# A change to a kernel

A Trainium2 kernel in Tile. Each change is traced through the code before it is run; then its result is given, and at the end why.

## The reference

~~~python
import jax, jax.numpy as jnp
from jax import lax
import numpy as np
D_MODEL = 1024
BATCH = 1
SEQ = 1024
DEPTH = 2
N_MIXERS = 2
N_A_LAYERS = (DEPTH + 1) // 2
N_B_LAYERS = DEPTH // 2
HGRN_EXPAND = 128
HGRN_HEADS = D_MODEL // HGRN_EXPAND
HGRN_HEAD_K = HGRN_EXPAND
HGRN_HEAD_V = D_MODEL // HGRN_HEADS
HGRN_CHUNK = 32
CONV_WIDTH = 31
D_FF = 4 * D_MODEL
DEEPNORM_ALPHA = (2.0 * DEPTH) ** 0.25
DEEPNORM_BETA = (8.0 * DEPTH) ** -0.25
LN_EPS = 1e-5
RMS_EPS = 1e-6
GATE_EPS = 1e-6
kernel_name = "hgrn2_conformer_interleaved_deepnorm"
def layer_norm(x, g, b):
    x32 = x.astype(jnp.float32)
    mu = jnp.mean(x32, axis=-1, keepdims=True)
    var = jnp.mean(jnp.square(x32 - mu), axis=-1, keepdims=True)
    y = (x32 - mu) * lax.rsqrt(var + LN_EPS) * g.astype(jnp.float32) + b.astype(jnp.float32)
    return y.astype(x.dtype)
def chunkwise_gated_recurrence(q, k, v, b):
    C = q.shape[-2]
    causal = jnp.tril(jnp.ones((C, C), dtype=bool))[:, :, None]
    def step(S, inp):
        qc, kc, vc, bc = inp
        diff = bc[..., :, None, :] - bc[..., None, :, :]
        decay = jnp.where(causal, jnp.exp(jnp.where(causal, diff, 0.0)), 0.0)
        scores = jnp.einsum('bhtd,bhsd,bhtsd->bhts', qc, kc, decay)
        o = (jnp.einsum('bhts,bhsv->bhtv', scores, vc)
             + jnp.einsum('bhtd,bhdv->bhtv', qc * jnp.exp(bc), S))
        b_last = bc[..., -1:, :]
        S = (jnp.exp(b_last)[..., 0, :, None] * S
             + jnp.einsum('bhsd,bhsv->bhdv', kc * jnp.exp(b_last - bc), vc))
        return S, o
    S0 = jnp.zeros(q.shape[1:3] + (q.shape[-1], v.shape[-1]), jnp.float32)
    _, o = lax.scan(step, S0, (q, k, v, b))
    return o
def hgrn2_mixer(h, w_in, lb, norm_g, w_out):
    B_, S_, D = h.shape
    H, dk, dv, C = HGRN_HEADS, HGRN_HEAD_K, HGRN_HEAD_V, HGRN_CHUNK
    nC = S_ // C
    proj = h @ w_in
    q, fz, v, g = jnp.split(proj, 4, axis=-1)
    q = jax.nn.silu(q.astype(jnp.float32))
    lb32 = lb.astype(jnp.float32)
    f = lb32 + (1.0 - lb32) * jax.nn.sigmoid(fz.astype(jnp.float32))
    log_f = jnp.log(jnp.maximum(f, GATE_EPS))
    k = 1.0 - f
    def to_chunks(t, d):
        return t.astype(jnp.float32).reshape(B_, nC, C, H, d).transpose(1, 0, 3, 2, 4)
    qc, kc, vc = to_chunks(q, dk), to_chunks(k, dk), to_chunks(v, dv)
    bc = jnp.cumsum(to_chunks(log_f, dk), axis=-2)
    o = chunkwise_gated_recurrence(qc, kc, vc, bc)
    o = o.transpose(1, 0, 3, 2, 4).reshape(B_, S_, H, dv)
    o = o * lax.rsqrt(jnp.mean(jnp.square(o), axis=-1, keepdims=True) + RMS_EPS)
    o = o * norm_g.astype(jnp.float32).reshape(H, dv)
    o = o.reshape(B_, S_, D) * jax.nn.silu(g.astype(jnp.float32))
    return o.astype(h.dtype) @ w_out
def conformer_conv_mixer(h, w_pw1, b_pw1, w_dw, b_dw, ln_g, ln_b, w_pw2, b_pw2):
    u = h @ w_pw1 + b_pw1
    a, gate = jnp.split(u, 2, axis=-1)
    u = a * jax.nn.sigmoid(gate)
    u = lax.conv_general_dilated(
        u, w_dw[:, None, :].astype(u.dtype), window_strides=(1,), padding=[(CONV_WIDTH - 1, 0)],
        dimension_numbers=('NWC', 'WIO', 'NWC'), feature_group_count=D_MODEL) + b_dw
    u = jax.nn.silu(layer_norm(u, ln_g, ln_b))
    return u @ w_pw2 + b_pw2
def setup_inputs(seed: int = 0) -> dict:
    key = jax.random.key(seed)
    ks = jax.random.split(key, 20)
    D, F, K = D_MODEL, D_FF, CONV_WIDTH
    beta = DEEPNORM_BETA
    def nrm(k, shape, scale):
        return jax.random.normal(k, shape, jnp.float32) * scale
    x = nrm(ks[0], (BATCH, SEQ, D), 1.0)
    ln_mix_g = 1.0 + nrm(ks[1], (DEPTH, D), 0.02)
    ln_mix_b = nrm(ks[2], (DEPTH, D), 0.02)
    ln_ffn_g = 1.0 + nrm(ks[3], (DEPTH, D), 0.02)
    ln_ffn_b = nrm(ks[4], (DEPTH, D), 0.02)
    ffn_w1 = nrm(ks[5], (DEPTH, D, F), D ** -0.5 * beta)
    ffn_w2 = nrm(ks[6], (DEPTH, F, D), F ** -0.5 * beta)
    col_scale = jnp.concatenate([jnp.ones((2 * D,), jnp.float32), jnp.full((D,), beta, jnp.float32),
                                 jnp.ones((D,), jnp.float32)])
    a_w_in = nrm(ks[7], (N_A_LAYERS, D, 4 * D), D ** -0.5) * col_scale
    a_lb_logits = nrm(ks[8], (N_A_LAYERS, D), 0.5)
    a_norm_g = 1.0 + nrm(ks[9], (N_A_LAYERS, D), 0.02)
    a_w_out = nrm(ks[10], (N_A_LAYERS, D, D), D ** -0.5 * beta)
    b_w_pw1 = nrm(ks[11], (N_B_LAYERS, D, 2 * D), D ** -0.5)
    b_b_pw1 = nrm(ks[12], (N_B_LAYERS, 2 * D), 0.02)
    b_w_dw = nrm(ks[13], (N_B_LAYERS, K, D), K ** -0.5)
    b_b_dw = nrm(ks[14], (N_B_LAYERS, D), 0.02)
    b_ln_g = 1.0 + nrm(ks[15], (N_B_LAYERS, D), 0.02)
    b_ln_b = nrm(ks[16], (N_B_LAYERS, D), 0.02)
    b_w_pw2 = nrm(ks[17], (N_B_LAYERS, D, D), D ** -0.5 * beta)
    b_b_pw2 = nrm(ks[18], (N_B_LAYERS, D), 0.02)
    return {"x": x, "ln_mix_g": ln_mix_g, "ln_mix_b": ln_mix_b, "ln_ffn_g": ln_ffn_g, "ln_ffn_b": ln_ffn_b,
            "ffn_w1": ffn_w1, "ffn_w2": ffn_w2,
            "a_w_in": a_w_in, "a_lb_logits": a_lb_logits, "a_norm_g": a_norm_g, "a_w_out": a_w_out,
            "b_w_pw1": b_w_pw1, "b_b_pw1": b_b_pw1, "b_w_dw": b_w_dw, "b_b_dw": b_b_dw,
            "b_ln_g": b_ln_g, "b_ln_b": b_ln_b, "b_w_pw2": b_w_pw2, "b_b_pw2": b_b_pw2}
def reference(x, ln_mix_g, ln_mix_b, ln_ffn_g, ln_ffn_b, ffn_w1, ffn_w2,
              a_w_in, a_lb_logits, a_norm_g, a_w_out,
              b_w_pw1, b_b_pw1, b_w_dw, b_b_dw, b_ln_g, b_ln_b, b_w_pw2, b_b_pw2):
    lb_soft = jax.nn.softmax(a_lb_logits.astype(jnp.float32), axis=0)
    lb_all = jnp.cumsum(lb_soft, axis=0) - lb_soft[0]
    for i in range(DEPTH):
        j = i // N_MIXERS
        if i % N_MIXERS == 0:
            mix = hgrn2_mixer(x, a_w_in[j], lb_all[j], a_norm_g[j], a_w_out[j])
        else:
            mix = conformer_conv_mixer(x, b_w_pw1[j], b_b_pw1[j], b_w_dw[j], b_b_dw[j],
                                       b_ln_g[j], b_ln_b[j], b_w_pw2[j], b_b_pw2[j])
        x = layer_norm(DEEPNORM_ALPHA * x + mix, ln_mix_g[i], ln_mix_b[i])
        ff = jnp.square(jax.nn.relu(x @ ffn_w1[i])) @ ffn_w2[i]
        x = layer_norm(DEEPNORM_ALPHA * x + ff, ln_ffn_g[i], ln_ffn_b[i])
    return x
_drawn_inputs = setup_inputs
def setup_inputs(seed=0):
    import zlib
    import numpy as np
    out = dict(_drawn_inputs(seed))
    spreads = {}
    factors = {'a_norm_g': 8.0,
     'b_b_pw1': 8.0,
     'b_b_dw': 7.133,
     'b_ln_g': 8.0,
     'b_ln_b': 8.0,
     'b_b_pw2': 4.16}
    for name, (base, spread) in spreads.items():
        noise = np.random.default_rng([zlib.crc32(name.encode()), seed]).standard_normal(out[name].shape)
        drawn = base * np.exp(spread * noise) if base else spread * noise
        out[name] = __import__('jax').numpy.asarray(drawn.astype(out[name].dtype))
    for name, factor in factors.items():
        out[name] = (out[name] * factor).astype(out[name].dtype)
    return out
~~~

## The kernel

This version passes the check below. Parts that the changes do not touch are left out, as marked.

~~~python
from contextlib import ExitStack
from math import prod
import concourse.bass as bass
import concourse.tile as tile
from concourse import mybir
from concourse.masks import make_identity
F32 = mybir.dt.float32
F32R = mybir.dt.float32r
I32 = mybir.dt.int32
AF = mybir.ActivationFunctionType
ALU = mybir.AluOpType
PSUM = bass.MemoryType.PSUM
P = 128
# ... lines 14 to 16 left out
H = 8
HT = 512
NTB = HT // P
TAPS = 31
PAD = TAPS - 1
NFC = 8
ALPHA = 4.0 ** 0.25
LN_EPS = 1e-5
RMS_EPS = 1e-6
GATE_EPS = 1e-6
QSCALE = 2.0**-30
# ... lines 28 to 34 stand in the diff
class Ring:
    def __init__(self, views):
        self.views, self.at = list(views), 0
    def __call__(self):
        self.at += 1
        return self.views[(self.at - 1) % len(self.views)]
class Slots:
    def __init__(self, nc, vector, slots, raws=None, spare=None, rate=0, when=()):
        self.nc, self.vector, self.slots, self.raws = nc, vector, slots, raws
        self.queue, self.todo, self.behind = [], [], []
        self.spare, self.rate, self.when, self.made = spare, rate, when, 0
    def plan(self, aps):
        self.todo.extend(aps)
    def split(self, slot, raw, c=slice(None)):
        self.nc.scalar.copy(out=slot[:, 0, c], in_=raw[:, c])
        self.vector.tensor_tensor(out=slot[:, 1, c], in0=raw[:, c], in1=slot[:, 0, c].bitcast(F32), op=ALU.subtract)
    def load(self, pieces=1):
        src, slot = self.todo.pop(0), self.slots()
        self.queue.append(slot)
        if isinstance(src, tuple):
            for i in range(2):
                self.nc.sync.dma_start(out=slot[:, i].bitcast(F32), in_=src[i])
            yield
            return
        raw = self.raws() if self.raws else slot[:, 1].bitcast(F32)
        if self.behind:
            self.nc.gpsimd.tensor_copy(out=raw[:, :1], in_=self.behind.pop())
        step = 1024 // pieces
        for i in range(pieces):
            c = slice(i * step, (i + 1) * step)
            self.nc.sync.dma_start(out=raw[:, c], in_=src[:, c])
            self.split(slot, raw, c)
            yield
        self.count(slot)
    def count(self, slot):
        if self.spare:
            self.made += 1
            if self.made in self.when and self.made * self.rate // 8 > (self.made - 1) * self.rate // 8:
                self.spare(slot[:, 1, :1].bitcast(F32))
    def ahead(self, n):
        while self.todo and len(self.queue) < n:
            for _ in self.load():
                pass
    def take(self, n=1):
        self.ahead(n)
        got, self.queue = self.queue[:n], self.queue[n:]
        return got
class Forms(Slots):
    def __init__(self, nc, vector, slots, raws, sums, spare=None, rate=0, when=()):
        super().__init__(nc, vector, slots, raws, spare, rate, when)
        self.sums = sums
    def form(self, raw):
        slot = self.slots()
        self.split(slot, raw)
        self.queue.append(slot)
        self.count(slot)
    def add(self, x, y, out=None):
# ... lines 92 to 94 left out
    def unit(self, aps, skip=0):
# ... lines 96 to 99 left out
        for x in a[skip:2]:
            self.form(x)
            yield
        s1 = self.add(a[2], a[3])
        s2 = self.add(s1, a[0])
        self.form(s2)
        yield
        self.form(s1)
        yield
        s2 = self.add(s2, a[1], s2)
        self.form(self.add(a[0], a[2], a[2]))
        yield
        self.form(s2)
        yield
        self.form(a[3])
        yield
    def ahead(self, n):
        while self.todo and len(self.queue) < n:
            units = self.todo[0]
            if isinstance(units[0], tuple):
                units = self.todo[0] = [self.unit(*u) for u in units]
# ... lines 121 to 148 stand in the diff
    def __getattr__(self, name):
        op = getattr(self.engine, name)
        def timed(*args, **kw):
            self.clock[0] += self.cost(name, args, kw)
            return op(*args, **kw)
        return timed
WAIT = object()
class Background:
    def __init__(self):
        self.jobs, self.pooled, self.chores = [], [], []
        self.pe, self.dve, self.pool, self.margin, self.hold = [0.0], [0.0], [0.0], 0.0, False
    def pump(self):
        now = self.pe[0] - self.margin
        while True:
            busy = False
            for jobs, clock in ((self.pooled, self.pool), (self.jobs, self.dve)):
                if jobs and clock[0] < now and not (self.hold and clock is self.pool):
                    busy |= self.step(jobs)
# ... lines 167 to 171 left out
    def step(jobs):
        at = next(jobs[0], jobs)
# ... lines 174 to 177 left out
        for jobs in (self.pooled, self.jobs):
# ... lines 179 to 183 left out
    def done(self):
# ... lines 185 to 194 left out
def body(ctx, tc, d, out):
    nc = tc.nc
    cst = ctx.enter_context(tc.tile_pool(name="cst", bufs=1))
    stat = ctx.enter_context(tc.tile_pool(name="stat", bufs=4))
    dram = ctx.enter_context(tc.tile_pool(name="dram", bufs=1, space=bass.MemoryType.DRAM))
    space = ctx.enter_context(tc.tile_pool(name="space", bufs=1)).ring(KBYTES * 1024)
    banks = ctx.enter_context(tc.tile_pool(name="ps", bufs=1, space=PSUM)).tile([P, 8, HT], F32, name="ps")
    edge = [0]
    def view(kb, shape, dt=F32, name="t"):
        at, top = int(kb * 1024), KBYTES * 1024
        if at < edge[0]:
            if edge[0] < top:
                space.tile([P, (top - edge[0]) // 4], F32, name="gap")
            edge[0] = 0
        if at > edge[0]:
            space.tile([P, (at - edge[0]) // 4], F32, name="gap")
        edge[0] = at + (prod(shape) + 7) // 8 * 32
        return space.tile([P, *shape], dt, name=name)
    def ring(kbs, shape, name, dt=F32):
        return Ring([view(kb, shape, dt, name) for kb in kbs])
    def run(kb, n, size):
        return [kb + i * size for i in range(n)]
    def slots(kbs, name):
        return ring(kbs, (2, 1024), name, F32R)
    def raws(kbs, name="raw"):
        return ring(kbs, (1024,), name)
    def bank(ids):
        return Ring([banks[:, i] for i in ids])
    class Room:
        def __init__(self, parts, want):
            self.rings = {}
            parts = [list(p) for p in parts]
            for name, (shape, n, *dt) in sorted(want.items(), key=lambda w: -prod(w[1][0])):
                kb, at = (prod(shape) + 7) // 8 / 32, []
                for _ in range(n):
                    part = next(p for p in parts if p[1] - p[0] >= kb)
                    at.append(part[0])
                    part[0] += kb
                self.rings[name] = ring(at, shape, name, *dt)
        def __call__(self, name):
            return self.rings[name]()
# ... lines 236 to 239 left out
    rings = {"mm": bank((0, 1, 2)), "aux": bank((3, 4))}
# ... lines 241 to 244 left out
    def product(ps, parts, start=True):
# ... lines 246 to 266 left out
    def half_x(kb, name):
        return view(kb, (2, KB, HT), F32R, name)
    order = ExitStack()
    order.enter_context(tc.manual_schedule(engines={mybir.EngineType.PE, mybir.EngineType.Pool, mybir.EngineType.SP}))
    par = cst.tile([P, NPAR], F32, name="par")
    ident = cst.tile([P, P], F32, name="ident")
    wide_t, rows = (HT,), (NTB, P)
    XF, VS, VO = {}, {}, {}
    x00, x10, x01, x11, t6 = [view(kb, (4, HT), F32, "xr") for kb in run(112, 5, 8)]
    a0, a1, a2, a3, s7 = [view(kb, (2, 1024), F32, "vr") for kb in run(152, 5, 8)]
    vd = [[dram.tile([P, NTB, HT], F32, name=f"vd{m}{n}") for n in range(2)] for m in range(2)]
    ticks, waiting = [0], []
    def later(n, job):
        if n:
            waiting.append((ticks[0] + n, job))
        else:
            job()
    def tick(n=1):
        for _ in range(n):
            ticks[0] += 1
# ... lines 287 to 306 stand in the diff
    def form_x(i):
        XF[i] = view({1: 0, 2: 16, 6: 32, 5: 48, 7: 64, 3: 80, 4: 96}[i], (2, 4, HT), F32R, f"xf{i}")
    def form_v(i):
        at = {1: (80, 88), 2: (96, 104), 5: (192, 200), 6: (208, 80), 7: (192, 200), 3: (208, 184), 4: (192, 200)}[i]
        VS[i] = [view(kb, (2, 1024), F32R, "vw") for kb in at]
    def outs_v(i):
        VO[i] = [view({1: 64, 6: 144, 5: 112, 4: 136}[i] + 2 * t, wide_t, F32, "vo") for t in range(NTB)]
    def cut_x(i, raw, ks=range(4)):
        if i not in XF:
            form_x(i)
        for k in ks:
            cut(XF[i][:, 0, k], XF[i][:, 1, k], raw[:, k])
    def cut_v(i, raw):
        form_v(i)
        for j in range(2):
            cut(VS[i][j][:, 0], VS[i][j][:, 1], raw[:, j])
    def load_x(raw, n, k0):
        for k in (0, 2):
            nc.sync.dma_start(out=raw[:, k : k + 2], in_=d["xT"][n, :, k0 + k : k0 + k + 2, :])
    def load_v(raw, m, i0):
        for j in range(2):
            nc.sync.dma_start(out=raw[:, j], in_=d["wv"][2 * m + i0 // 2, j])
    def v_form(i):
        return [[(two(XF[i], k, slice(t * P, (t + 1) * P)), two(VS[i][k // 2], slice((k % 2) * HT, (k % 2 + 1) * HT))) for k in range(4)] for t in range(NTB)]
    def v_out(i, t):
        ps = banks[:, 4 + t] if i in (2, 5, 3) else banks[:, t]
        o = VO[{1: 1, 2: 1, 6: 6, 3: 6, 5: 5, 7: 5, 4: 4}[i]][t]
        if i in (1, 6, 5):
            nc.scalar.copy(out=o, in_=ps)
            return
        if i == 4:
            nc.scalar.activation(o, ps, AF.Copy, scale=-1.0)
        elif i == 7:
            vector.scalar_tensor_tensor(out=o, in0=o, scalar=-1.0, in1=ps, op0=ALU.mult, op1=ALU.subtract)
        else:
# ... lines 342 to 355 stand in the diff
    load_x(x10, 0, 4)
    load_v(a1, 0, 2)
    form_x(1)
    form_v(1)
    outs_v(1)
    for k in range(4):
        c = slice((k % 2) * HT, (k % 2 + 1) * HT)
        cut(XF[1][:, 0, k], XF[1][:, 1, k], x00[:, k])
        cut(VS[1][k // 2][:, 0, c], VS[1][k // 2][:, 1, c], a0[:, k // 2, c])
    products([banks[:, t] for t in range(NTB)], v_form(1))
    load_x(x01, 1, 0)
    load_v(a2, 1, 0)
# ... lines 368 to 377 stand in the diff
    qs = cst.tile([P, 1], F32, name="qs")
# ... lines 379 to 454 stand in the diff
    count = {"at": 0}
    qk, gates, vts = {}, {}, {}
    def mul(o, a, b):
        vector.tensor_tensor(out=o, in0=a, in1=b, op=ALU.mult)
    def cutout(t, at, dims):
        return bass.AP(tensor=t.tensor, offset=t.offset + at, ap=[t.ap[0], *dims])
# ... lines 461 to 467 stand in the diff
        Q, K = B[:, 0], B[:, 1]
        vt = vts.pop(2 * h + half)
        load_values(2 * h + half + 1)
        F = p1("f")
        vector.tensor_scalar(out=F, in0=K, scalar1=GATE_EPS, scalar2=None, op0=ALU.max)
        nc.scalar.activation(K, K, AF.Identity, bias=qs, scale=-QSCALE)
        mul(Q, Q, F)
        T = p1("T")
        totals = {1: F}
        at = 0
        for n in (2, 4, 8, 16, 32, 64, 128):
            totals[n] = T[:, at : at + HT // n]
            at += HT // n
# ... lines 481 to 494 left out
        rt, kd = p1("rt"), p1("kd")
# ... lines 496 to 527 left out
        kt = p1("kt")
# ... lines 529 to 531 left out
        state = carry.pop(h) if half else None
        for c in range(NTB):
# ... lines 534 to 539 left out
            if half == 0 or c < NTB - 1:
# ... lines 541 to 547 left out
                state = new
# ... lines 549 to 554 left out
        sq = p1("sq")
# ... lines 556 to 567 left out
        on = p1("u" if h == H - 1 else "on")
# ... lines 569 to 602 left out
    def pair_product(p, i, f, st):
        kind, j = PAIRS[p]
        ps = banks[:, st["banks"]["a" if i == 2 else "b" if i in (5, 3) else "z"]]
        for k in range(4):
# ... lines 607 to 611 left out
            if k < 3:
                slot()
        if i in (1, 6, 5):
            if i == 5:
                gate_some(True)
            st[i] = p1("t")
            nc.scalar.copy(out=st[i], in_=ps)
        elif i == 2:
            vector.tensor_tensor(out=st[1], in0=st[1], in1=ps, op=ALU.add)
            settled(kind, j, 0, 0, st[1])
        elif i == 7:
            vector.scalar_tensor_tensor(out=st[5], in0=st[5], scalar=-1.0, in1=ps, op0=ALU.mult, op1=ALU.subtract)
            settled(kind, j, 1, 1, st[5])
        elif i == 3:
            vector.tensor_tensor(out=st[6], in0=st[6], in1=ps, op=ALU.add)
            settled(kind, j, 0, 1, st[6])
# ... lines 628 to 640 stand in the diff
        one[2] += 1
        if next(one[1], one) is one:
            done.add(one[0])
            active.remove(one)
        return True
    def slot():
        tick()
        pace[0] += pace[1]
        while pace[0] >= 1:
            pace[0] = pace[0] - 1 if step() else 0.0
    def gate_out(h, half):
        u, g = p1("u"), gates.pop((h, half))
        nc.sync.dma_start(out=u, in_=od[h][half])
        def rest():
            mul(u, u, g)
            nc.sync.dma_start(out=zd[half][:, h, :], in_=u)
            stored.add((h, half))
        pending.append(rest)
        later(6, lambda: pending and pending[0] is rest and pending.pop(0)())
    pending, stored = [], set()
    def gate_some(force=False):
        for h, half in sorted(gates):
# ... lines 663 to 684 left out
    def tail(i):
# ... lines 686 to 692 left out
        elif i == 7:
            wb.ahead(3)
            back.append(ring(run(64, 8, 2), wide_t, "back"))
            assert len(stored) == 2 * H - 4
            gated(0, range(H - 2))
        elif i == 3:
            for half in range(2):
                u, g = back[0](), gates.pop((H - 2, half))
                nc.sync.dma_start(out=u, in_=od[H - 2][half])
                mul(u, u, g)
                into(half, H - 2, u)
        elif i == 4:
            wb.ahead(4)
            last_head(0)
            wa_raw.append(raws((80, 84)))
            wa.ahead(4)
    def last_head(half):
        assert (H - 1, half) in done
        u, g = lastly[half], gates.pop((H - 1, half))
# ... lines 712 to 738 stand in the diff
        pace[1] = 240 / 308 if p else 0.0
        for i in ORDER:
            if kind == "q" and i == 2:
                while any(a[0][0] <= j - 3 for a in active) or recs and recs[0][0] <= j - 3:
# ... lines 743 to 750 stand in the diff
        if kind == "q":
            recs += [(j, 0), (j, 1)]
    ws = [wb.take(4), wa.take(4)]
    early_out = ((0, 0), (1, 0), (2, 0))
    for (t, n), ps in zip(early_out, (banks[:, i] for i in range(3))):
# ... lines 756 to 764 left out
    gated(1, range(H - 2))
    last_head(1)
    tick(100)
    assert not waiting and not pending
    order.close()
    def split(hi, lo, ps, scale=None):
        if scale is None:
            nc.scalar.copy(out=hi, in_=ps)
            vector.tensor_tensor(out=lo, in0=ps, in1=hi.bitcast(F32), op=ALU.subtract)
        else:
            nc.scalar.activation(hi, ps, AF.Copy, scale=scale)
            vector.scalar_tensor_tensor(out=lo, in0=ps, scalar=scale, in1=hi.bitcast(F32), op0=ALU.mult, op1=ALU.subtract)
# ... lines 777 to 784 left out
    def rstd_of(bs):
        mv = stat.tile([P, 5], F32, tag="mv", name="mv")
# ... lines 787 to 790 left out
    def moments(yt):
# ... lines 792 to 794 left out
        mv = rstd_of(bs)
# ... lines 796 to 799 left out
        m = stat.tile([P, 5], F32, tag="mv", name="mv")
# ... lines 801 to 824 left out
    def blocks(name, layer, c):
# ... lines 826 to 839 left out
    for half in range(2):
# ... lines 841 to 851 left out
    def x1_form(t, i, src=None, k=0):
# ... lines 853 to 862 left out
    for half in range(2):
# ... lines 864 to 880 left out
    class Up:
        def __init__(self):
            self.zs, self.ws = bank((0, 1, 2, 5)), bank((6, 7))
            self.c = ring(run(56, 4, 2), wide_t, "c")
            self.hr = ring(run(168, 2, 8), (2, 2, HT), "hr")
            self.t = ring(run(184, 4, 2), (2, 256), "ht")
            self.of = {}
# ... lines 888 to 896 left out
        def form(self, c, i, f, copies=None, late=False):
            u = self.of.setdefault(c, {})
            for q in range(2):
                parts = [(two(f, slice((q * 4 + k) * P, (q * 4 + k + 1) * P)), two(xf[i], k)) for k in range(4)]
                if i == 1:
                    u["z", q] = self.zs()
                if i in (2, 5):
                    u["w", q] = self.ws()
                ps = u["w" if i in (2, 5, 3) else "z", q]
                product(ps, parts, i in (1, 2, 5))
                if i in (1, 6, 5):
                    t = u[i, q] = (copies or self.c)()
                    nc.scalar.copy(out=t, in_=ps)
                elif i == 4:
                    self.put(u["h", q], 1, 0, self.c(), ps, -1.0)
                else:
                    t = u[{2: 1, 7: 5, 3: 6}[i], q]
                    vector.tensor_tensor(out=t, in0=t, in1=ps, op=ALU.add)
                    if i == 2:
                        if not late:
                            self.first(u, q)
                        continue
                    m, n, scale = {7: (1, 1, -1.0), 3: (0, 1, 1.0)}[i]
                    self.put(u["h", q], m, n, t, t, scale)
            if i == 4:
                for q in range(2):
                    b = [[u["h", q][:, k, :, n * 256 : (n + 1) * 256] for n in range(2)] for k in range(2)]
                    t = {i: self.t() for i in (5, 6, 7, 4)}
                    forms_of(b, lambda i: t[i])
                    for i, src in ((1, b[0][0]), (2, b[1][0]), (3, b[1][1]), *t.items()):
                        store(0, c, i, q, src)
                del self.of[c]
    def up_half(layer, c, half, w, st, xt):
# ... lines 930 to 933 left out
        for j in range(4):
# ... lines 935 to 940 left out
            at = slice(j % 2 * 4 + j // 2, j % 2 * 4 + j // 2 + 3, 2)
            nc.scalar.activation(mine[:, at], r.rearrange("p (a n) -> p a n", a=2), AF.Square)
        if half == 0:
            nc.sync.dma_start(out=ha[c].rearrange("p (a n) -> p a n", n=256), in_=hr)
            return
        b = [[hr[:, k * 4 + n * 2 : k * 4 + n * 2 + 2] for n in range(2)] for k in range(2)]
        t = {i: st["t"]() for i in (5, 6, 7, 4)}
# ... lines 948 to 957 stand in the diff
        place = {1: (0, 0, ALU.add), 2: (0, 0, ALU.add), 6: (0, 1, ALU.add), 5: (1, 1, ALU.subtract), 7: (1, 1, ALU.subtract)}
        place.update({3: (0, 1, ALU.add), 4: (1, 0, ALU.subtract)})
        def one(gi, i, f, h, start=False):
            half, tb = divmod(gi, 2)
            def tok(q):
                return slice(q * HT + half * 256 + tb * P, q * HT + half * 256 + (tb + 1) * P)
            parts = [(two(hp, tok(q)), two(fp, slice(q * HT, (q + 1) * HT))) for fp, hp in zip(f, h) for q in range(2)]
            product((w if i in (2, 5, 3) else z)[gi], parts, start)
        def into(gi, i):
            half, tb = divmod(gi, 2)
            m, n, op = place[i]
            yv, ps = y[half][:, n * 2 + tb, m * HT : (m + 1) * HT], (w if i in (2, 5, 3) else z)[gi]
            if i in (1, 6, 5, 4):
                vector.scalar_tensor_tensor(out=yv, in0=yv, scalar=ALPHA, in1=ps, op0=ALU.mult, op1=op)
            else:
                vector.tensor_tensor(out=yv, in0=yv, in1=ps, op=op)
        for i in ORDER:
            for c in range(NFC if i != 4 else 2):
                f, h = fw.take(), fh.take()
# ... lines 977 to 984 left out
            if i == 3:
                rings["aux"] = bank((4, 5))
                rows = [lambda gi=gi: after(gi // 2, 2 + gi % 2) for gi in range(4)]
# ... lines 988 to 1005 left out
    def spare(after):
        if not hold:
            return
        slot, raw = hold
# ... lines 1010 to 1018 left out
        if ahead:
            name, at = ahead.pop(0)
# ... lines 1021 to 1024 left out
    fw = Forms(nc, vector, slots((144, 152, 48, 112, 120), "fw"), raws(run(192, 4, 4)), raws(run(160, 2, 4), "sum"), spare, 3, range(44))
    fw.todo = [[(blocks("w1q", 0, c), 2 if c < 2 else 0)] for c in range(NFC)]
    up = Up()
    def x1_late(t):
        turn(y[1][:, t, :], xf[3], t, 4, 4)
        tt[t].update(forms_of(yb[t], lambda i: t7s(), (7,)))
# ... lines 1031 to 1035 left out
    up.form(0, 1, early[0].take(1)[0])
    up.form(0, 2, early[1].take(1)[0], late=True)
    up.form(1, 1, early[1].take(1)[0], ring((208, 210), wide_t, "c1"))
    fw.ahead(1)
    up.form(1, 2, early[2].take(1)[0], late=True)
    up.settle(0)
    fw.ahead(3)
    up.ws = bank((6, 7, 3, 4))
    for c in range(NFC):
        for i in ORDER[2 if c < 2 else 0 :]:
            (f,) = fw.take(1)
            fw.ahead(3)
# ... lines 1048 to 1058 stand in the diff
        for half in range(2):
            for t in range(NTB):
                nc.gpsimd.tensor_copy(out=y[half][:, t, :1], in_=after)
                nc.sync.dma_start(out=y[half][:, t, :], in_=kept[half][t])
    xa, xb = half_x(64, "xa"), half_x(112, "xb")
    x2T, sT, x3T = [xa, xb], [xa, xb], [xa, None]
    def to_conv(half, t):
        def normed():
            if half == 0 and t % 2:
                norm(y[half][:, t, :], g, b)
            else:
                act_norm(y[half][:, t, :], g, b, (wa if half else fw).raws(), x2T[0][:, 1, KB - 1, 2 * P - 1 : 2 * P].bitcast(F32) if half else None)
# ... lines 1071 to 1073 left out
        else:
            bg.chores.append(normed)
        bg.chores.append(lambda: turn(y[half][:, t, :], x2T[half], t, 0, KB))
    wa = Slots(nc, vector, slots([192, 200, 208, 96, 104, 176], "wa"), raws(run(20, 3, 4)))
    steps = [(w[:-1], int(w[-1])) for w in SEQ.split()]
# ... lines 1079 to 1098 left out
    def pointwise(half, j):
# ... lines 1100 to 1116 left out
        sums = {}
# ... lines 1118 to 1138 left out
    def convolve(half, j, u, sums, other):
# ... lines 1140 to 1166 left out
        late.append(back)
    def normalise(half):
        for job in conv[KB * half : KB * half + KB]:
            bg.flush(job)
        while late:
            late.pop(0)()
        mv = stat.tile([P, NTB, 5], F32, tag="mv4", name="mv", bufs=2)
        for t in range(NTB):
            vector.bn_aggr(mv[:, t, 0:2], cs[half][:, t])
        vector.tensor_scalar(out=mv[:, :, 2:3], in0=mv[:, :, 1:2], scalar1=LN_EPS, scalar2=None, op0=ALU.add)
# ... lines 1177 to 1182 stand in the diff
                cv = ct[half][:, t, n * HT : (n + 1) * HT]
                if n == 0 and t % 2:
                    vector.tensor_scalar(out=cv, in0=cv, scalar1=mv[:, t, 3:4], scalar2=mv[:, t, 4:5], op0=ALU.mult, op1=ALU.add)
                else:
                    nc.scalar.activation(cv, cv, AF.Identity, bias=mv[:, t, 4:5], scale=mv[:, t, 3:4])
    def finish(half):
        st = sT[half]
        def one(j):
            pt = rings["aux"]()
# ... lines 1192 to 1195 left out
            gj, bj = par[:, CLG + j : CLG + j + 1], par[:, CLB + j : CLB + j + 1]
            nc.scalar.activation(sg, pt, AF.Sigmoid, bias=bj, scale=gj)
            nc.scalar.activation(z, pt, AF.Identity, bias=bj, scale=gj)
            vector.tensor_tensor(out=z, in0=z, in1=sg, op=ALU.mult)
            split(st[:, 0, j, :], st[:, 1, j, :], z)
# ... lines 1201 to 1226 left out
    for op, i in steps:
        if op + str(i) in ("P10", "S0", "S1", "UA0", "UB0"):
            bg.done()
# ... lines 1230 to 1236 left out
        elif op == "N":
            normalise(i)
        elif op == "F":
            finish(i)
        elif op == "S":
            second(i)
        elif op == "UA":
            up_half(1, i, 0, wa, stA, x3T[0])
        else:
            if i == 0:
# ... lines 1247 to 1253 stand in the diff
                fh.ahead(2)
            up_half(1, i, 1, wa, stB, x3T[1])
    y = ct
    g, b = gain(120, "ln_ffn", 1)
    junk = view(8, (1024,), F32, "junk")
    def last_norm(half, t):
        yt, r0 = y[half][:, t, :], half * HT + t * P
        if (half, t) not in ((1, 0), (1, 1)):
# ... lines 1262 to 1265 left out
        def end():
            for n in range(2):
                c = slice(n * HT, (n + 1) * HT)
                vector.scalar_tensor_tensor(out=yt[:, c], in0=yt[:, c], scalar=mu, in1=g[:, c], op0=ALU.subtract, op1=ALU.mult)
                vector.scalar_tensor_tensor(out=yt[:, c], in0=yt[:, c], scalar=rs, in1=b[:, c], op0=ALU.mult, op1=ALU.add)
                nc.sync.dma_start(out=out[r0 : r0 + P, c], in_=yt[:, c])
        return end
    down_all(y, fw, fh, last_norm)
def _layout(inputs):
# ... lines 1275 to 1294 left out
    w2 = i["ffn_w2"].reshape(2, NFC, 2, 2, P, 2, HT)
# ... lines 1296 to 1315 left out
def kernel(**inputs):
# ... lines 1317 to 1320 left out
    for name, a in _layout(inputs).items():
        arrays[f"in_{name}_dram"] = a
        aps[name] = nc.dram_tensor(f"in_{name}_dram", a.shape, mybir.dt.from_np(a.dtype), kind="ExternalInput").ap()
# ... lines 1324 to 1328 left out
~~~

## The check

Each version is built for the chip and then run in the instruction-level simulator with its race detector on. The run must end, and the outputs must be finite and agree with the reference within bounds. A version can fail by a data race, a semaphore race, a deadlock, NaN or inf, wrong values, a read of memory that it has not written, or a refusal by the build. The simulator fills memory that was never written with NaN and refuses most reads of bytes that still belong to an earlier tile. Tile gives a tile its slot at its first write; tiles of one tag take their slots in the order in which the code first writes them, while other ready work may be reordered; a deadlock over slots is found when the kernel is built.

## Change 1, to the kernel above

~~~diff
--- before.py
+++ after.py
@@ -28,7 +28,7 @@
 NRM, LB, BPW1, BDW, CLG, CLB, TAP = 0, 8, 16, 32, 40, 48, 56
 NPAR = TAP + KB * TAPS
 KBYTES = 220
-PAIRS = [("q", 0), ("q", 1), ("q", 2), ("g", 0), ("q", 3), ("q", 4), ("g", 1), ("q", 5), ("q", 6), ("g", 2), ("q", 7), ("g", 3)]
+PAIRS = [("q", 0), ("q", 1), ("q", 2), ("q", 3), ("g", 0), ("q", 4), ("q", 5), ("g", 1), ("q", 6), ("q", 7), ("g", 2), ("g", 3)]
 NPOOL = 12
 SEQ = "P00 P01 P02 P03 P04 P05 P06 P07 P10 P11 P12 P13 N0 P14 F0 P15 S0 P16 P17 UA0 UA1 UA2 UA3 UA4 N1 UA5 F1 UA6 S1 UA7 UB0 UB1 UB2 UB3 UB4 UB5 UB6 UB7"
 ORDER = (1, 2, 6, 5, 7, 3, 4)
@@ -121,28 +121,6 @@
             if all([next(u, units) is None for u in units]):
                 continue
             self.todo.pop(0)
-class Blocks(Slots):
-    def __init__(self, blocks, *rest):
-        super().__init__(*rest)
-        self.blocks = blocks
-    def load(self, pieces=1):
-        (i, c), slot = self.todo.pop(0), self.slots()
-        self.queue.append(slot)
-        w, pair = self.blocks[c]
-        srcs = {1: (w[0], w[2]), 2: (w[1], w[3]), 6: (pair[0], w[3]), 5: (w[2], w[3]), 7: (pair[0],), 3: (pair[0], pair[1]), 4: (w[3],)}[i]
-        got = [self.raws() for _ in srcs]
-        for raw, src in zip(got, srcs):
-            self.nc.sync.dma_start(out=raw, in_=src)
-        if i in (1, 2):
-            self.split(slot, got[0])
-            self.vector.tensor_tensor(out=got[1], in0=got[1], in1=got[0], op=ALU.add)
-            self.nc.sync.dma_start(out=pair[i - 1], in_=got[1])
-        else:
-            if len(got) > 1:
-                self.vector.tensor_tensor(out=got[0], in0=got[0], in1=got[1], op=ALU.add)
-            self.split(slot, got[0])
-        yield
-        self.count(slot)
 class Clocked:
     def __init__(self, engine, clock, cost):
         self.engine, self.clock, self.cost = engine, clock, cost
@@ -287,20 +265,29 @@
             for at, job in [w for w in waiting if w[0] <= ticks[0]]:
                 waiting.remove((at, job))
                 job()
-    def pair_sums(t, w, gap, half=False):
-        n = 1 if half else 2
+    def value_sums(t, w, gap):
         def flat(x):
             return x.rearrange("a p n -> p a n")
-        nc.sync.dma_start(out=flat(t)[:, 0:2], in_=flat(w)[:, 0 : 4 : n] if n == 2 else flat(w)[:, 0:2])
-        if n == 2:
-            nc.sync.dma_start(out=flat(t)[:, 2:4], in_=flat(w)[:, 0:2])
-        parts = [lambda: nc.gpsimd.dma_start(out=flat(t)[:, 0:2], in_=flat(w)[:, 2:4], accum_op=ALU.add)]
-        for i in (2, 3) if n == 2 else (1,):
-            parts.append(lambda i=i: nc.gpsimd.dma_start(out=flat(t)[:, i], in_=flat(t)[:, i - 1], accum_op=ALU.add, max_dma_last_dim=4096))
-        parts.append(lambda: summed.append(t))
+        nc.sync.dma_start(out=flat(t), in_=flat(w)[:, 0:2])
+        later(gap, lambda: nc.gpsimd.dma_start(out=flat(t), in_=flat(w)[:, 2:4], accum_op=ALU.add))
+        later(2 * gap, lambda: nc.gpsimd.dma_start(out=flat(t)[:, 1], in_=flat(t)[:, 0], accum_op=ALU.add, max_dma_last_dim=4096))
+    sums = {}
+    def block_sums(name, layer, c, after=None, gap=0):
+        t = sums[name, layer, c] = dram.tile([4, P, 1024], F32, name=f"sum_{name}{layer}{c}")
+        v, w = t.rearrange("a p n -> p a n"), d[name][layer, c].rearrange("a p n -> p a n")
+        if after is not None:
+            nc.sync.dma_start(out=t[0:4:2, 0, 0:1], in_=after)
+        nc.sync.dma_start(out=v[:, 0:2], in_=w[:, 0:4:2])
+        later(gap // 2, lambda: nc.sync.dma_start(out=v[:, 2:4], in_=w[:, 0:2]))
+        parts = [lambda: nc.gpsimd.dma_start(out=v[:, 0:2], in_=w[:, 2:4], accum_op=ALU.add)]
+        for i in (2, 3):
+            parts.append(lambda i=i: nc.gpsimd.dma_start(out=v[:, i], in_=v[:, i - 1], accum_op=ALU.add, max_dma_last_dim=4096))
         for i, part in enumerate(parts):
-            later((min(i, len(parts) - 2) + 1) * gap, part)
-    summed = []
+            later((i + 1) * gap, part)
+    to_sum = [(*of, c) for of in (("w2", 0), ("w2", 1)) for c in range(NFC)]
+    def form(name, layer, c, i):
+        w, t = d[name][layer, c], sums[name, layer, c]
+        return {1: w[0], 2: w[1], 6: t[2], 5: t[1], 7: t[0], 3: t[3], 4: w[3]}[i]
     def cut(hi, lo, raw):
         nc.scalar.copy(out=hi, in_=raw)
         vector.tensor_tensor(out=lo, in0=raw, in1=hi.bitcast(F32), op=ALU.subtract)
@@ -342,14 +329,15 @@
             vector.tensor_tensor(out=o, in0=o, in1=ps, op=ALU.add)
         m, n = {2: (0, 0), 3: (0, 1), 7: (1, 1), 4: (1, 0)}[i]
         nc.sync.dma_start(out=vd[m][n][:, t, :], in_=o)
-    def v_products(i):
+    def v_products(i, jobs=()):
         for t, parts in enumerate(v_form(i)):
             product(banks[:, 4 + t] if i in (2, 5, 3) else banks[:, t], parts, i in (1, 2, 5))
             v_out(i, t)
-            if t == 3 and i in (2, 5, 6):
-                p = {2: 0, 5: 1, 6: 2}[i]
-                pair_sums(psum[p], d["wp"][p], 8)
+            if t < len(jobs):
+                jobs[t]()
             tick(4)
+    early_order = ExitStack()
+    early_order.enter_context(tc.manual_schedule(engines={mybir.EngineType.DVE, mybir.EngineType.Activation}))
     for k in range(4):
         nc.sync.dma_start(out=x00[:, k], in_=d["xT"][0, :, k, :])
         nc.sync.dma_start(out=a0[:, k // 2, (k % 2) * HT : (k % 2 + 1) * HT], in_=d["wv"][0, k // 2, :, (k % 2) * HT : (k % 2 + 1) * HT])
@@ -368,10 +356,9 @@
     load_v(a3, 1, 2)
     load_x(x11, 1, 4)
     nc.sync.dma_start(out=par, in_=d["par"])
-    psum = [dram.tile([4, P, HT], F32, name=f"psum{p}") for p in range(12)]
     vsum = dram.tile([2, 2, P, 1024], F32, name="vsum")
     for j in range(2):
-        pair_sums(vsum[:, j], d["wv"][:, j], 4, True)
+        value_sums(vsum[:, j], d["wv"][:, j], 4)
     make_identity(nc, ident)
     nhalf = cst.tile([P, 8], F32, name="nhalf")
     nc.gpsimd.memset(nhalf, -0.5)
@@ -379,76 +366,92 @@
     nc.gpsimd.memset(qs, QSCALE)
     def power_m_half(dst, src, n):
         nc.gpsimd.tensor_tensor(out=dst, in0=src, in1=nhalf[:, :n], op=ALU.pow)
-    cut_x(2, x10)
-    cut_v(2, a1)
-    for t in range(NTB):
-        v_out(1, t)
     def add_v(out, x, y):
         for j in range(2):
             vector.tensor_tensor(out=out[:, j], in0=x[:, j], in1=y[:, j], op=ALU.add)
     def sum_v(out, i):
         for j in range(2):
             nc.sync.dma_start(out=out[:, j], in_=vsum[i, j])
+    def diff(out, x, y, ks):
+        for k in ks:
+            vector.tensor_tensor(out=out[:, k], in0=x[:, k], in1=y[:, k], op=ALU.subtract)
+    def minus(out, x, y, ks):
+        for k in ks:
+            vector.scalar_tensor_tensor(out=out[:, k], in0=x[:, k], scalar=-1.0, in1=y[:, k], op0=ALU.mult, op1=ALU.subtract)
+    cut_x(2, x10)
+    cut_v(2, a1)
     for k in range(4):
-        vector.tensor_tensor(out=x00[:, k], in0=x00[:, k], in1=x01[:, k], op=ALU.subtract)
+        diff(x00, x00, x01, (k,))
         cut_x(5, x00, (k,))
     add_v(a2, a2, a3)
+    for t in range(NTB):
+        v_out(1, t)
     cut_v(5, a2)
-    v_products(2)
-    for k in range(4):
-        vector.scalar_tensor_tensor(out=t6[:, k], in0=x00[:, k], scalar=-1.0, in1=x11[:, k], op0=ALU.mult, op1=ALU.subtract)
-        cut_x(6, t6, (k,))
-    add_v(a0, a2, a0)
-    cut_v(6, a0)
+    def x6(*ks):
+        for k in ks:
+            minus(t6, x00, x11, (k,))
+            cut_x(6, t6, (k,))
+    def x7(*ks):
+        for k in ks:
+            diff(x01, x11, x01, (k,))
+            cut_x(7, x01, (k,))
+    def x4(*ks):
+        for k in ks:
+            minus(x10, t6, x10, (k,))
+            cut_x(4, x10, (k,))
+    sum_v(a1, 1)
+    sum_v(s7, 0)
+    v_products(2, [lambda: x6(0, 1), lambda: x6(2, 3), lambda: add_v(a0, a2, a0), lambda: cut_v(6, a0)])
     outs_v(5)
-    sum_v(s7, 0)
-    sum_v(a1, 1)
-    v_products(5)
-    for k in range(4):
-        vector.tensor_tensor(out=x01[:, k], in0=x11[:, k], in1=x01[:, k], op=ALU.subtract)
-        cut_x(7, x01, (k,))
-    cut_v(7, s7)
-    for k in range(4):
-        vector.scalar_tensor_tensor(out=x10[:, k], in0=t6[:, k], scalar=-1.0, in1=x10[:, k], op0=ALU.mult, op1=ALU.subtract)
-    outs_v(6)
-    v_products(6)
-    cut_x(3, x11)
-    cut_v(3, a1)
-    outs_v(4)
-    v_products(7)
-    cut_x(4, x10)
     lg = par[:, LB : LB + H]
     sm = cst.tile([P, 4, H], F32, name="sm")
     lb, oml, nrm = cst.tile([P, H], F32, name="lb"), cst.tile([P, H], F32, name="oml"), cst.tile([P, H], F32, name="nrm")
-    vector.tensor_tensor(out=sm[:, 0], in0=lg, in1=lg, op=ALU.subtract)
-    nc.scalar.activation(sm[:, 1], sm[:, 0], AF.Exp)
-    vector.reciprocal(sm[:, 2], sm[:, 1])
-    vector.tensor_tensor(out=sm[:, 3], in0=sm[:, 1], in1=sm[:, 2], op=ALU.mult)
-    vector.tensor_tensor(out=lb, in0=sm[:, 3], in1=sm[:, 3], op=ALU.subtract)
-    vector.tensor_scalar(out=oml, in0=lb, scalar1=-1.0, scalar2=1.0, op0=ALU.mult, op1=ALU.add)
-    vector.tensor_scalar(out=nrm, in0=par[:, NRM : NRM + H], scalar1=1.0 / QSCALE, scalar2=None, op0=ALU.mult)
+    def bounds():
+        vector.tensor_tensor(out=sm[:, 0], in0=lg, in1=lg, op=ALU.subtract)
+        nc.scalar.activation(sm[:, 1], sm[:, 0], AF.Exp)
+        vector.reciprocal(sm[:, 2], sm[:, 1])
+        vector.tensor_tensor(out=sm[:, 3], in0=sm[:, 1], in1=sm[:, 2], op=ALU.mult)
+        vector.tensor_tensor(out=lb, in0=sm[:, 3], in1=sm[:, 3], op=ALU.subtract)
+        vector.tensor_scalar(out=oml, in0=lb, scalar1=-1.0, scalar2=1.0, op0=ALU.mult, op1=ALU.add)
+        vector.tensor_scalar(out=nrm, in0=par[:, NRM : NRM + H], scalar1=1.0 / QSCALE, scalar2=None, op0=ALU.mult)
+    v_products(5, [lambda: x4(0, 1), lambda: x4(2, 3), bounds])
+    outs_v(6)
+    v_products(6, [lambda: x7(0, 1), lambda: x7(2, 3), lambda: cut_v(7, s7)])
+    v_products(7, [lambda: cut_x(3, x11, (0, 1)), lambda: cut_x(3, x11, (2, 3)), lambda: cut_v(3, a1)])
+    outs_v(4)
     od = [[dram.tile([P, HT], F32, name=f"od{h}{n}") for n in range(2)] for h in range(H)]
     zd = [dram.tile([P, H, HT], F32, name=f"zd{n}") for n in range(2)]
-    praw, vs = ring(run(112, 5, 2), wide_t, "pr"), ring(run(122, 3, 2), rows, "v")
     fs = ring((152, 156, 128, 132), (2, HT), "fs", F32R)
-    made, loaded = [], []
-    def load_form():
-        n = forms[0]
-        if n == 7 * len(PAIRS):
+    free = [view(kb, wide_t, F32, "pr") for kb in run(112, 5, 2)]
+    total = view(122, wide_t, F32, "total")
+    made, blocks_of, at_block, at_form = [], {}, [0], [0]
+    def load_block():
+        p, b = divmod(at_block[0], 4)
+        if p < len(PAIRS) and free:
+            at_block[0] += 1
+            raw = blocks_of[p, b] = free.pop(0)
+            nc.sync.dma_start(out=raw, in_=d["wp"][p, b])
+    def make_form():
+        p, i = divmod(at_form[0], 7)
+        if p == len(PAIRS):
             return
-        forms[0] += 1
-        p, i = n // 7, ORDER[n % 7]
-        w, t = d["wp"][p], psum[p]
-        assert i in (1, 2, 4) or any(x is t for x in summed)
-        loaded.append(praw())
-        nc.sync.dma_start(out=loaded[-1], in_={1: w[0], 2: w[1], 6: t[2], 5: t[1], 7: t[0], 3: t[3], 4: w[3]}[i])
-    def make_form():
-        if loaded:
-            s, raw = fs(), loaded.pop(0)
-            cut(s[:, 0], s[:, 1], raw)
-            made.append(s)
-            load_form()
-    forms = [0]
+        at_form[0] += 1
+        i, b, s = ORDER[i], [blocks_of.get((p, k)) for k in range(4)], fs()
+        hi, lo = s[:, 0], s[:, 1]
+        def plus(out, x, y):
+            vector.tensor_tensor(out=out, in0=x, in1=y, op=ALU.add)
+        if i == 6:
+            plus(total, b[0], b[3])
+            plus(b[1], b[1], total)
+        elif i == 5:
+            plus(b[2], b[2], b[3])
+        cut(hi, lo, total if i == 6 else b[{1: 0, 2: 1, 5: 2, 7: 0, 3: 1, 4: 3}[i]])
+        if i == 2:
+            plus(b[0], b[0], b[2])
+        made.append(s)
+        if i in (5, 7, 3, 4):
+            free.append(b[{5: 2, 7: 0, 3: 1, 4: 3}[i]])
+            load_block()
     rps = {"pd": 3, "pe": 4, "pc": 5, "po": 6}
     def ps1(name):
         return banks[:, 7, :P] if name == "pst" else banks[:, rps[name]].rearrange("p (a b) -> p a b", a=NTB)
@@ -461,7 +464,7 @@
     def load_values(i):
         if i < 2 * H:
             h, half = divmod(i, 2)
-            vts[i] = view(168, rows, F32, "v") if i == 2 * H - 1 else vs()
+            vts[i] = view(176, rows, F32, "v") if i == 2 * H - 1 else vs()
             nc.sync.dma_start(out=vts[i], in_=vd[h // 4][half][:, :, h % 4 * P : (h % 4 + 1) * P])
     def recurrence(h, half):
         B = qk[h, half]
@@ -628,13 +631,17 @@
         else:
             settled(kind, j, 1, 0, None, ps)
         slot()
-    recs, active, done, pace = [], [], set(), [0.0, 0.0]
+    recs, active, done, pace, alone = [], [], set(), [0.0, 0.0], [False]
     def step():
         if recs and (not active or len(active) == 1 and active[0][2] >= 7):
             at = recs.pop(0)
             active.append([at, recurrence(*at), 0])
         if not active:
             return False
+        if len(active) == 1 and (recs or active[0][0] == (0, 0)):
+            alone[0] = not alone[0]
+            if alone[0]:
+                return True
         one = active[0]
         if len(active) == 2 and active[0][2] - active[1][2] > 7:
             one = active[1]
@@ -712,27 +719,28 @@
         mul(u, u, g)
         into(half, H - 1, u)
     for _ in range(5):
-        load_form()
-    for _ in range(4):
-        make_form()
-    v_products(3)
-    cut_v(4, a3)
-    v_products(4)
-    fs.views += [view(kb, (2, HT), F32R, "fs") for kb in (136, 140)]
+        load_block()
+    v_products(3, [lambda: cut_v(4, a3), make_form, make_form])
+    v_products(4, [make_form])
+    early_order.close()
+    fs.views += [view(kb, (2, HT), F32R, "fs") for kb in (160, 164)]
+    make_form()
     p1 = Room(
-        ((144, 152), (160, KBYTES)),
+        ((144, 152), (168, KBYTES)),
         {
-            "qk": ((2, HT), 6), "kd": ((2, HT), 1), "t": (wide_t, 4), "sq": (wide_t, 2), "at": (rows, 2), "f": (wide_t, 2), "T": (wide_t, 2),
-            "kt": (rows, 1), "o": (rows, 2), "on": (wide_t, 1), "u": (wide_t, 2), "mask": ((3, P), 1), "rt": ((P,), 1), "state": ((P,), 2),
+            "qk": ((2, HT), 6), "t": (wide_t, 4), "sq": (wide_t, 2), "at": (rows, 2), "T": (wide_t, 2),
+            "kt": (rows, 1), "o": (rows, 1), "v": (rows, 1), "on": (wide_t, 1), "u": (wide_t, 2), "mask": ((3, P), 1), "rt": ((P,), 1), "state": ((P,), 2),
         },
     )
+    vs = ring((124, 126), rows, "v")
+    vs.views += p1.rings["v"].views
+    p1.rings.update(Room(((136, 144),), {"kd": ((2, HT), 1), "f": (wide_t, 2)}).rings)
     mask = p1("mask")
     at_ = [p1("at") for _ in range(2)]
     nc.sync.dma_start(out=mask, in_=d["mask"])
     for t in at_:
         nc.gpsimd.memset(t, 0.0)
     load_values(0)
-    make_form()
     for p, (kind, j) in enumerate(PAIRS):
         st = {"banks": dict(turn_of)}
         turn_of = {"z": turn_of["a"], "a": turn_of["b"], "b": turn_of["z"]}
@@ -743,8 +751,8 @@
                     step()
             pair_product(p, i, made.pop(0), st)
             make_form()
-            if i == 6 and p + 3 < len(PAIRS):
-                pair_sums(psum[p + 3], d["wp"][p + 3], 12)
+            if (7 * p + ORDER.index(i)) % 8 == 1 and p < len(PAIRS) - 1:
+                block_sums(*to_sum.pop(0), gap=12)
             gate_some()
             if p == len(PAIRS) - 1:
                 tail(i)
@@ -948,10 +956,8 @@
         forms_of(b, lambda i: t[i])
         for i, src in ((1, b[0][0]), (2, b[1][0]), (3, b[1][1]), *t.items()):
             store(layer, c, i, None, src)
-    def down_weights(layer):
-        return [(d["w2"][layer, c], [dram.tile([P, 1024], F32, name=f"pair{layer}{c}{k}") for k in range(2)]) for c in range(NFC)]
     def plan_down(layer, fw, fh):
-        fw.plan([(i, c) for i in ORDER for c in range(NFC)])
+        fw.plan([form("w2", layer, c, i) for i in ORDER for c in range(NFC)])
         fh.plan([hf[layer][c][i] for i in ORDER for c in range(NFC)])
     def down_all(y, fw, fh, after, then=None, first=None):
         z, w = [banks[:, gi] for gi in range(4)], [banks[:, 4 + gi] for gi in range(4)]
@@ -1048,11 +1054,13 @@
             if (c, i) == (0, 7):
                 bg.done()
             up.form(c, i, f)
+        if c in (1, 3, 5, 7):
+            block_sums(*to_sum.pop(0), f[:2, 1, :1].bitcast(F32))
         if c == 0:
             up.settle(1)
             hold += [view(208, (2, 1024), F32, "spare"), view(216, (1024,), F32, "next")]
     y = [view(32 + 16 * h, (NTB, D), F32, "y") for h in range(2)]
-    fw = Blocks(down_weights(0), nc, vector, slots([112, 120, 144, 152, 128, 136, 168], "dw"), raws([192, 196, 200, 204, 160, 164], "dr"), spare, 5, range(12, 56))
+    fw = Slots(nc, vector, slots([112, 120, 144, 152, 128, 136, 168], "dw"), raws([192, 196, 200, 204, 160, 164], "dr"), spare, 5, range(12, 56))
     fh = Slots(nc, vector, slots([0, 8, 16, 24, 96, 104, 176], "dh"))
     g, b = gain(184, "ln_ffn", 0)
     def residual(after):
@@ -1177,6 +1185,9 @@
         nc.gpsimd.tensor_tensor(out=mv[:, :, 3:4], in0=mv[:, :, 2:3], in1=nhalf[:, :NTB].rearrange("p (a b) -> p a b", b=1), op=ALU.pow)
         vector.scalar_tensor_tensor(out=mv[:, :, 4:5], in0=mv[:, :, 0:1], scalar=-1.0, in1=mv[:, :, 3:4], op0=ALU.mult, op1=ALU.mult)
         normed[0] = 1
+        if half == 1:
+            for of in to_sum:
+                block_sums(*of, mv[:2, 0, 4:5])
         gate[1] = [mv[:, 0, 4:5]] * 2
         for n in range(2):
             for t in range(NTB):
@@ -1247,7 +1258,7 @@
                 wa.raws = raws((184, 188))
                 stB = {"hr": ring(run(0, 2, 16), (8, 2, 256), "hb"), "r": ring(run(128, 2, 2), wide_t, "r"), "t": ring(run(112, 4, 4), (2, 2, 256), "ht")}
             if i == NFC - 2:
-                fw = Blocks(down_weights(1), nc, vector, slots([64, 72, 144, 152, 200, 208, 112], "dw"), raws([132, 136, 140, 104, 108, 176], "dr"))
+                fw = Slots(nc, vector, slots([64, 72, 144, 152, 200, 208, 112], "dw"), raws([132, 136, 140, 104, 108, 176], "dr"))
                 fh = Slots(nc, vector, slots([80, 88, 160, 168, 96, 16, 24], "dh"))
                 plan_down(1, fw, fh)
                 fw.ahead(2)
~~~

### Trace

1. The hunks, in order.
   - `PAIRS` is reordered.
   - Class `Blocks` is deleted.
   - `pair_sums` becomes `value_sums`, and `block_sums`, `to_sum` and `form` are added. They touch DRAM tiles `sum_*` and `vsum`.
   - `v_products` takes `jobs`. `early_order` puts DVE and ACT under manual order.
   - The early phase is reordered: `sum_v`, `x6`, `x7`, `x4`, `bounds`, views 0 to 220 KB.
   - `load_form` becomes `load_block`, with five 2 KB raws at 112 and `total` at 122.
   - The last `vts` view moves from 168 to 176.
   - `step` gains `alone`.
   - The rooms `p1` and `vs` and the views 160/164 change.
   - `block_sums` is called in the pair loop, in the up loop and in `normalise(1)`.
   - `fw` becomes `Slots` twice.

2. Pairs and block forms. Take block b of pair p as w0..w3. `make_form` goes through ORDER 1, 2, 6, 5, 7, 3, 4.
   - i=1 cuts w0.
   - i=2 cuts w1, then b0 = w0+w2.
   - i=6 gives total = w0+w2+w3 and b1 = w1+total.
   - i=5 gives b2 = w2+w3.
   - i=7 cuts b0 = w0+w2, i=3 cuts b1 (all four), i=4 cuts w3.
   
   The removed table gave t[2], t[1], t[0], t[3] with exactly those sums. The forms agree.

3. Can `blocks_of.get` return None? Five loads first fill blocks (0,0) to (0,3) and (1,0). Forms 5, 7, 3 and 4 of pair 0 each free one raw and load (1,1), (1,2), (1,3) and (2,0). Form 1 of pair 1 needs (1,0), which is loaded. Form 2 needs b1, b0 and b2, all loaded by then. The cycle repeats, and at the last pair `p < len(PAIRS)` stops the loads. Closed.

4. `to_sum` holds 16 entries. The pair loop pops where 7p+idx = 1, 9, ..., 73, all below 77, so 10 entries. The up loop pops 4 and `normalise(1)` sums the last 2. All eight layer 0 entries are among the first ten, ahead of `plan_down(0)`. Layer 1 is complete at N1, before UB6 plans it. Deferred parts with gap 12 need 36 ticks, and `tick(100)` drains them before `assert not waiting`. The late calls have gap 0, so `later` runs them immediately. The counts close.

5. Room space. The parts are 8 + 52 = 60 KB. Wanted: qk 24, t 8, sq 4, at 4, T 4, kt 2, o 2, v 2, on 2, u 4, mask 1.5, rt 0.5, state 1. The sum is 59 KB = 60416 bytes against 61440. The largest pieces go first: qk takes 144, 148, 168, 172, 176, 180, and the smaller ones follow. The second room is 8 KB for kd 4 and f 4, an exact fit. The view for the last values moves by 8 KB, as the room's start does, so it lies over the same kind of qk slot as before.

6. Views in the early phase: does a new tile cover one that is still to be read?
   - XF 4 at 96 is cut during `v_products(5)`; VS 2 at 96/104 was last used in `v_products(2)`.
   - VO 5 at 112 follows `x6`, the last reader of x00.
   - VO 6 at 144 follows `x4`, the last reader of t6.
   - XF 7 at 64 comes after VO 1's final use by product 2.
   - XF 3 at 80 is cut in product 7, after VS 6's second half.
   - VO 4 at 136 follows `cut_x(3, x11, ...)`.
   - VS 3's half at 184 follows `cut_v(7, s7)`.
   
   These hold in program order, which the manual order keeps for DVE and ACT.

7. Values of the X forms. `x4` now runs before `x7`. It reads t6 and x10 only, while `x7` writes x01 from x11 and x01. No operand is shared, so both results match the old code.

8. Contents of `vsum`. `value_sums(vsum[:, j], d["wv"][:, j], 4)` issues `nc.sync.dma_start(out=flat(t), in_=flat(w)[:, 0:2])` at once, so vsum[0]=w0 and vsum[1]=w1. The adds are `later(gap, ...)` and `later(2 * gap, ...)`. With n=4 and n=8, `later` takes `if n:` and appends to `waiting`, so no instruction is emitted. The jobs wait for tick T+4 (t += w[2:4]) and tick T+8 (t[1] += t[0]), T being the tick count at that call.

9. Who reads `vsum`, and when? The new code calls `sum_v(a1, 1)` and `sum_v(s7, 0)` before `v_products(2, ...)`. The question is whether any tick falls between. The lines there are `make_identity`, the memsets, `cut_x(2)`, `cut_v(2)`, the four `diff`/`cut_x(5)` trips, `add_v`, the four `v_out(1, t)` and `cut_v(5)`. The printed bodies of `cut_x`, `cut_v`, `cut` and `v_out` contain no `tick`. The first tick is `tick(4)` at the end of trip t=0 of `v_products(2)`. Both reads are therefore written before either accumulating DMA exists.

10. Could the dependency tracking repair this? It orders accesses as the code writes them: the read follows the plain copy and the later accumulate follows the read. That is ordered, so no race arises, and the read delivers w0 and w1. The old code issued `sum_v` after `v_products(2)`, whose 16 ticks had emitted both adds. The DMA page of the Trainium skill says that a dependent DMA should wait for the earlier one's completion; here the needed earlier DMA has not been emitted at all.

11. Size of the effect. `cut_v(7, s7)` should cut w0+w2, as form 7 in step 2, but cuts w0. `cut_v(3, a1)` should cut w0+w1+w2+w3 but cuts w1. Form 7 feeds VO 5 and vd[1][1], and form 3 feeds VO 6 and vd[0][1]. VO 5 and VO 6 appear in the later sums too. The missing terms are whole weight blocks of the same scale as the ones present. The values v enter every head's recurrence, and the errors are of order one. The RMS norm keeps them finite, and no unwritten byte is read, since the plain copies fill vsum first.

12. Remaining spots. `block_sums(..., after=...)` writes a [2,1] corner from an SBUF slice of two partitions, then overwrites it with `v[:, 0:2]`; t[0:4:2] also touches row 2, which is rewritten by the `v[:, 2:4]` copy. `alone` alternates idle steps, and `return True` with an active recurrence still advances on the next call, so the `while` loop ends. No certain deadlock appears; the ring's slot handling under the manual order is not fully printed.

13. Forecast. The early reads of `vsum` are certain on every schedule and give finite wrong values. A slot deadlock at build is only a remote possibility. The run is expected to end with outputs outside the bounds.

Verdict before the run: it gives wrong values (chance of passing: 4 in 100).

### Result

The version gave wrong values.

~~~text
output 0 (1, 1024, 1024): relative error 6.253e-01 (under 2e-2 is asked for); farthest at (0, 823, 76): 1.3651602268218994 for -2.102964401245117
~~~

## Trying a fix

Steps 8, 9 and 11 found it: the early `sum_v` calls leave unsummed blocks in `s7` and `a1`, giving output 0's relative error 6.253e-01 against 2e-2. Both reads belong after `v_products(2, ...)`, whose ticks emit the adds. The `block_sums` readers stand after their adds.

~~~diff
--- before.py
+++ after.py
@@ -400,8 +400,8 @@
             minus(x10, t6, x10, (k,))
             cut_x(4, x10, (k,))
-    sum_v(a1, 1)
-    sum_v(s7, 0)
     v_products(2, [lambda: x6(0, 1), lambda: x6(2, 3), lambda: add_v(a0, a2, a0), lambda: cut_v(6, a0)])
     outs_v(5)
+    sum_v(s7, 0)
+    sum_v(a1, 1)
     lg = par[:, LB : LB + H]
     sm = cst.tile([P, 4, H], F32, name="sm")
~~~

The first two trips of `v_products(2)` reach ticks 4 and 8, so both adds precede the moved reads in the code and dependency tracking orders them. The sums are needed only at `cut_v(7, s7)` and `cut_v(3, a1)`, during products 6 and 7. No view or space total changes. The remaining risk is a second numerical fault in the reordered pairs or views, hidden until now; the sums and lifetimes recounted from the printed lines speak against one. Chance of passing: 90 in 100.

The patched version passed the check.

The pass confirms the repair: with both reads behind `v_products(2, ...)`, the sums are complete and the outputs agree (the patched version was not run on a chip). It cures the fault without an explicit wait in the code: the reads now follow the adds as written, so Tile orders them after the adds. It gives up only the early placement of the two `sum_v` loads; the reordered products and `block_sums` stay. The printed lines show no other place to mend, and the patched run tested the remaining hunks only together.

## Why change 1 failed

The deciding rule comes from the code: a write handed to `later` with a nonzero gap joins the program only when `tick` reaches its count, and dependencies follow the order in which accesses are then written. Before the change, the 16 ticks of `v_products(2)` stood ahead of the reads and protected them; `assert not waiting` after `tick(100)` comes too late to do so. A chip would be harmed, since the program itself asks for the wrong sums (not run).

The trace in hindsight. Steps 8 to 10 decided it. Step 11 has the right cause but misstates the spread. "VO 5 and VO 6 appear in the later sums too" is false: once products 7 and 3 have updated them, they are only stored to `vd`. The path it missed is PSUM: product 4 does not start afresh in `banks[:, t]`, so `vd[1][0]` inherits the error of product 7, while `vd[0][0]` stays right. Step 12 left slot handling open; the first run ended with values and the patched version, which keeps those lines, passed, so no deadlock arose there. The counts of 10, 4 and 2 sums and of 59 KB in 60 KB recount correctly.

To carry over. When a change moves a read, a queued write or the ticks between them in a kernel that emits some writes through a tick-driven queue, count the ticks between queuing and the read; dependency tracking cannot order a read after a write not yet emitted.
